# A change to a kernel

A Trainium2 kernel in Tile. Each change is traced through the code before it is run; then its result is given, and at the end why.

## The inputs

From the reference program:

~~~python
D_MODEL = 1024
BATCH = 1
SEQ = 512
DEPTH = 2
HEAD_DIM = 64
GROUP_HEADS = 4
GROUP_WIDTH = GROUP_HEADS * HEAD_DIM
N_GROUPS = 4
D_MIX = N_GROUPS * GROUP_WIDTH
NSA_HEADS = GROUP_HEADS
GDN_HEADS = GROUP_HEADS
MLSTM_HEADS = GROUP_HEADS
CMP_STRIDE = 16
CMP_BLOCK = 2 * CMP_STRIDE
CMP_HIDDEN = 256
SLC_BLOCK = 64
N_SLC = 16
N_LOCAL_SLC = 2
WINDOW = 512
Q_BLOCK = 128
FORCE = 1e6
N_BUCKETS = 32
MAX_DISTANCE = 128
SC_WIDTH = 3
GDN_CONV = 4
GDN_CHUNK = 64
MLSTM_CHUNK = 64
D_FF = 2816
N_SUBLAYERS = 3
EPS = 1e-6
D_IN = sum(s for _, s in IN_LAYOUT)
D_MIX_2 = D_MODEL
D_SGU = D_MIX_2 // 2
SGU_GROUPS = 4
SGU_GROUP_DIM = D_SGU // SGU_GROUPS
CHUNK = 128
D_ATTN = D_MIX_2 - D_SGU
N_HEADS = 4
HEAD_DIM_2 = D_ATTN // N_HEADS // 2
V_HEAD_DIM = 2 * HEAD_DIM_2
ROT_DIM = HEAD_DIM_2 // 4
ROPE_THETA = 500000.0
CONV_WIDTH = 3
D_IN_2 = 2 * D_SGU + 3 * D_ATTN
_first_inputs = second_inputs
_narrow_inputs = second_inputs
_drawn_inputs = setup_inputs
def setup_inputs(seed=0):
    out = dict(first_inputs(seed))
    for name, value in second_inputs(seed + 1).items():
        if name != "x":
            out[name + "_2"] = value
    return out
def setup_inputs(seed=0):
    import zlib
    import numpy as np
    out = dict(_drawn_inputs(seed))
    spreads = {}
    factors = {'q_norm_g': 8.0,
     'k_norm_g': 8.0,
     'gdn_norm_g': 8.0,
     'mlstm_norm_g': 8.0,
     'mix_norm_g': 2.828,
     'lambda_q1_2': 4.917,
     'lambda_k1_2': 3.483}
    for name, (base, spread) in spreads.items():
        noise = np.random.default_rng([zlib.crc32(name.encode()), seed]).standard_normal(out[name].shape)
        drawn = base * np.exp(spread * noise) if base else spread * noise
        out[name] = jnp.asarray(drawn.astype(out[name].dtype))
    for name, factor in factors.items():
        out[name] = (out[name] * factor).astype(out[name].dtype)
    return out
~~~

## The kernel

This version passes the check below. Parts that the changes do not touch are left out, as marked.

~~~python
import math
from contextlib import ExitStack
import numpy as np
import concourse.bass as bass
import concourse.tile as tile
from concourse import mybir
from concourse._compat import with_exitstack
F32 = mybir.dt.float32
R = mybir.dt.float32r
I32 = mybir.dt.int32
AF = mybir.ActivationFunctionType
ALU = mybir.AluOpType
AX = mybir.AxisListType
PSUM = bass.MemoryType.PSUM
L, T, D, F = 2, 512, 1024, 2816
NF = F // 128
# ... lines 17 to 39 stand in the diff
LK = 3
FULL = slice(0, T)
SPLIT = (slice(0, T // 2), slice(T // 2, T))
# ... lines 43 to 45 left out
LAMBDA_INIT = [0.8 - 0.6 * float(np.exp(-0.3 * l)) for l in range(L)]
def _layout(parts):
    at, n = {}, 0
    for name, w in parts:
        at[name] = (n, w)
# ... lines 51 to 63 stand in the diff
def _constants():
    c = np.zeros((128, NCONST), np.float32)
    def put(name, a):
        s, w = CONST[name]
# ... lines 68 to 76 stand in the diff
    put("posS", np.where(v < u, 0.0, NEG))
    put("m1", ((u // 2 == v // 2) & (u % 2 == 1) & (v % 2 == 0)))
# ... lines 79 to 112 left out
def body(ctx: ExitStack, tc: tile.TileContext, a, out, stages=None):
    nc = tc.nc
    V, S, P, PE = nc.vector, nc.scalar, nc.gpsimd, nc.tensor
    if stages is None:
        stages = []
# ... lines 118 to 121 left out
        stages += [("final", 0)]
    SETS = {AF.Ln: LNEXP, AF.Exp: LNEXP, AF.Silu: SILU, AF.Sin: SILU, AF.Gelu_apprx_tanh: GELU}
    tab_now = {"set": None, "load": None, "uses": []}
    def after(ins, names):
# ... lines 126 to 131 stand in the diff
            after(ld.ins, tab_now["uses"])
            tab_now.update(set=s, load=ld.ins.name, uses=[])
    def act(dst, src, f, **kw):
        s = SETS.get(f)
        if s is not None:
            table(s)
        r = S.activation(dst, src, f, **kw)
        if s is not None:
            after(r.ins, [tab_now["load"]])
            tab_now["uses"].append(r.ins.name)
        return r
    const = ctx.enter_context(tc.tile_pool(name="const", bufs=1))
    acts = ctx.enter_context(tc.tile_pool(name="acts", bufs=1))
    wraw = ctx.enter_context(tc.tile_pool(name="wraw", bufs=3))
    wsp = ctx.enter_context(tc.tile_pool(name="wsp", bufs=WB))
    ps = ctx.enter_context(tc.tile_pool(name="ps", bufs=1, space=PSUM))
    def pt(name="p"):
        return ps.tile([128, 512], F32, name=name, tag="ps", bufs=8 - PD)
    def pd(name="p"):
        return ps.tile([128, 512], F32, name=name, tag="pd", bufs=PD)
    def tt(name="t", dt=F32):
        return acts.tile([128, T], dt, name=name, tag="t", bufs=NT)
    xs = [tt("x") for _ in range(8)]
    xd = ctx.enter_context(tc.tile_pool(name="xd", bufs=1, space=bass.MemoryType.DRAM))
# ... lines 156 to 159 left out
    cst = const.tile([128, NCONST], F32, name="cst")
    def K(name):
        s, w = CONST[name]
        return cst[:, s : s + w]
    def C(name, i, n=1):
# ... lines 165 to 171 stand in the diff
    V.memset(eps, EPS)
    sel = const.tile([128, 8], R, name="sel")
# ... lines 174 to 185 stand in the diff
    for j in range(2):
        act(cond[:, j * T : j * T + T], cbc[j], AF.Silu)
    have = {}
    mod = const.tile([128, 144], F32, name="mod")
    V.memset(mod, 0.0)
    gcol = const.tile([128, 8], F32, name="gcol")
    scol = const.tile([128, 8], F32, name="scol")
    gate = const.tile([128, 8], F32, name="gate")
    units = []
    def add_w(ap, subs):
        units.append((ap, subs))
    def add_ada(l, i):
        units.append((a["ada"][l, i], ("ada", l, i)))
    ada_l = [0, 0]
    def ada_until(l, n):
        while ada_l[l] < n:
# ... lines 202 to 208 stand in the diff
                    add_w(w13[l, f], [(0, 1024), (1024, 1024)])
                if f > 2 and ada and ada_l[ada[0]] < ada[1]:
                    ada_until(ada[0], min(ada[1], ada_l[ada[0]] + ada[2][f % 2]))
            n = (k1 - k0) // 2 * 128
            for d in range(8):
                add_w(w2[l, d][:, k0 * 128 : k1 * 128], [(0, n), (n, n)])
    for st, l in stages:
        if st == "ffn1":
            if stages[0] == (st, l):
# ... lines 218 to 225 stand in the diff
        if st == "mix":
            ada_until(l, 24)
            i, cut = 0, SLOT["T"]
            while i < NSLOT or cut is not None:
# ... lines 230 to 236 stand in the diff
                i += n
            ada_until(l, 36)
            for u in range(4):
                add_w(a["w_out"][l, u], [(0, 1024), (1024, 1024)])
# ... lines 241 to 253 left out
    RB = 3
    raws = {}
    state = {"u": 0, "s": 0}
    ready = []
    def load(i):
        if i < len(units):
            src = units[i][0]
            t = wraw.tile([128, 2048], F32, name="raw", tag="raw")
            if len(src.shape) == 3:
                n = src.shape[1] * src.shape[2]
                nc.sync.dma_start(t[:, :n].rearrange("p (a n) -> p a n", a=src.shape[1]), src)
            else:
                nc.sync.dma_start(t[:, : src.shape[1]], src)
            raws[i] = t
    def split_one():
# ... lines 269 to 288 left out
        if done:
# ... lines 290 to 292 left out
            load(u + RB)
        return True
    def pump(n=2):
# ... lines 296 to 308 stand in the diff
        pump(min(2, WB - held))
        return w[:, 0], w[:, 1]
    def mm3(o, w, c, rhs, k, start, stop, sl=FULL):
        wh, wl = w
        ah, al = rhs[k]
        c = slice(c * 128, c * 128 + 128)
        PE.matmul(o[:, sl], wh[:, c], ah[:, sl], start=start, stop=False)
        PE.matmul(o[:, sl], wh[:, c], al[:, sl], start=False, stop=False)
        PE.matmul(o[:, sl], wl[:, c], ah[:, sl], start=False, stop=stop)
    def split(t):
        hi = tt("hi", R)
        S.copy(hi, t)
        lo = t.bitcast(R)
        V.tensor_sub(lo, t, hi.bitcast(F32))
        return hi, lo
    def hilo(src, bias=None):
        hi, lo = tt("hi", R), tt("lo", R)
        if bias is None:
            S.copy(hi, src)
            V.tensor_sub(lo, src, hi.bitcast(F32))
        else:
            act(hi, src, AF.Identity, bias=bias)
            V.scalar_tensor_tensor(lo, src, bias, hi.bitcast(F32), op0=ALU.add, op1=ALU.subtract)
        return hi, lo
    sums = {}
    def sum_sq(d, sl=FULL):
        if d == 0:
            sums["s"] = tt("ss")
            act(sums["s"], xs[0][:, :], AF.Square)
        else:
            q = tt("sq")
            act(q[:, sl], xs[d][:, sl], AF.Square)
            V.tensor_add(sums["s"][:, sl], sums["s"][:, sl], q[:, sl])
    def rstd_of(src_ps, n, dst):
        act(dst, src_ps, AF.Ln, bias=eps, scale=1.0 / n)
        act(dst, dst, AF.Exp, scale=-0.5)
    def x_rstd(sl):
        p = pt()
        PE.matmul(p[:, sl], ones, sums["s"][:, sl], start=True, stop=True)
        r = tt("rstd")
        rstd_of(p[:, sl], D, r[:, sl])
        return r
    def scale_shift(l, s, c=slice(0, 8)):
        m = mod[:, l * 72 + s * 24 :]
        b = C("ada_b", l * 72 + s * 24, 24)
        c2 = slice(c.start + 8, c.stop + 8)
        V.tensor_add(scol[:, c], m[:, c], b[:, c])
        V.scalar_tensor_tensor(gcol[:, c], m[:, c2], 1.0, b[:, c2], op0=ALU.add, op1=ALU.add)
        V.tensor_mul(gcol[:, c], gcol[:, c], C("norm_g", (l * 3 + s) * 8, 8)[:, c])
    def norm_begin(st, l):
        nm = {"h": [(tt("hi", R), tt("lo", R)) for _ in range(0 if st in ("final", "raw") else 8)], "sc": None}
# ... lines 360 to 366 left out
    def h_part(nm, r, k, u, sl):
        h_u(nm, r, k, u, sl)
        h_hl(nm, k, u, sl)
    def h_u(nm, r, k, u, sl):
        V.scalar_tensor_tensor(u, xs[k][:, sl], nm["gc"][:, k : k + 1], r[:, sl], op0=ALU.mult, op1=ALU.mult)
    def h_hl(nm, k, u, sl):
# ... lines 373 to 413 stand in the diff
        if f != 1.0:
            V.tensor_scalar(gate, gate, f, None, op0=ALU.mult)
    def x_add(p, d, gated, sl=FULL):
        if gated:
# ... lines 418 to 424 stand in the diff
            n = nk // nw
            for i in range(k0, k1):
                k = order[i]
                mm3(p, ws[k // n], k % n, rhs, k, i == 0, i == nk - 1, sl)
        lead = []
# ... lines 430 to 447 left out
        nm = norm_begin(*nxt)
        with tc.manual_schedule(engines=ORD):
# ... lines 450 to 455 left out
        A, B = SPLIT
        ws = [[take() for _ in range(nw)] for d in range(2)]
# ... lines 458 to 517 left out
    def ffn(l, sub, gated, h, pre, nxt, first, hook):
        for hi, (k0, k1) in enumerate(HALVES):
            nk = k1 - k0
            gs = []
            early = []
            for f in range(k0, k1):
# ... lines 524 to 532 stand in the diff
                    pr = [pre.pop(0) if pre else project(h) for _ in range(2)]
                if gated:
                    s = tt("s")
                    act(s, pr[0], AF.Silu)
# ... lines 537 to 565 left out
    def tok_project(h, n, wide=False):
        def mm(p, i, k, w):
            q, c = slice(i * 128, i * 128 + 128), slice(k % 2 * n, k % 2 * n + n)
            PE.matmul(p[:, :n], h[k][0][:, q], w[0][:, c], start=k == 0, stop=False)
            PE.matmul(p[:, :n], h[k][1][:, q], w[0][:, c], start=False, stop=False)
            PE.matmul(p[:, :n], h[k][0][:, q], w[1][:, c], start=False, stop=k == 7)
        if wide:
            t = [pt() for _ in range(4)]
            for u in range(4):
                w = next_w()
                for k in (2 * u, 2 * u + 1):
                    for i in range(4):
                        mm(t[i], i, k, w)
                if TY & 1:
                    yield None
            for p in t:
                yield p
            return
        ws = [next_w(j + 1) for j in range(4)]
        for i in range(4):
            p = pd()
            for k in range(8):
                mm(p, i, k, ws[k // 2])
                if k == 3:
                    yield None
            yield p
    t5 = {}
    def t5_prep():
        tb = const.tile([128, 4, 256], F32, name="tb")
        tcb = const.tile([128, 4, 4, 32], F32, name="tcb")
        P.memset(tcb, NEG)
        with tc.tile_pool(name="t5d", bufs=1, space=bass.MemoryType.DRAM) as dp:
# ... lines 598 to 604 stand in the diff
                p = pt("pt5")
                PE.matmul(p[0:4, :], tab, oh[0:33, :], start=True, stop=True)
                S.copy(rv[0:4, :], p[0:4, :])
                nc.sync.dma_start(dr[:, :, j * 512 : (j + 1) * 512], rv[0:4, None, :].to_broadcast([4, 128, 512]))
# ... lines 609 to 626 left out
    def bcol(c, n):
        return c[:, :, None].to_broadcast([128, c.shape[1], n])
    def bmat(m, n):
        return m[:, None, :].to_broadcast([128, n, m.shape[1]])
    def v4(p):
        return p.rearrange("p (a b) -> p a b", a=4)
    def weave(gens):
        gens = [[g, n] for g, n in gens]
        while gens:
            for e in list(gens):
                for _ in range(e[1]):
                    try:
                        next(e[0])
                    except StopIteration:
                        gens.remove(e)
                        break
    def masked_min(o, p, n, add, f, m):
        b = min(n, 256)
        V.tensor_tensor_reduce(o[:, n - b :], p[:, n - b : n], add[:, 256 - b :], scale=f, scalar=-NEG, op0=ALU.add,
                               op1=ALU.min, accum_out=m)
        if n > b:
            V.tensor_tensor_reduce(o[:, : n - b], p[:, : n - b], K("cneg")[:, 0:1].to_broadcast([128, n - b]), scale=f,
                                   scalar=m, op0=ALU.add, op1=ALU.min, accum_out=m)
# ... lines 650 to 671 stand in the diff
            q = tt("hq")
            V.scalar_tensor_tensor(q, src[p], gcols[:, p : p + 1], r, op0=ALU.mult, op1=ALU.mult)
            y[k0 + p] = hilo(q)
    def mix(l, h, pre, nxt):
        set_gate(l, 1, 1.0)
        have = {}
        y = [None] * 8
        spill = []
        for d in range(8):
            spill.append(xd.tile([128, T], F32, name="xd", tag=f"x{d}"))
            nc.sync.dma_start(spill[d], xs[d])
            xs[d] = None
        bi = lambda p, m: C("b_in", l * NSLOT + SLOT[p] + m)
# ... lines 685 to 689 left out
        def bank(i):
            c = BANKS[i]
            return pd() if c == "d" or c == "y" and "y" in have else pt()
        def proj():
            if pre:
                have["p"] = pre.pop(0)
                yield
                return
            w = next_w()
            p = pd()
            for k in range(8):
                mm3(p, w, k, h, k, k == 0, k == 7)
                if k == 3:
# ... lines 703 to 718 stand in the diff
                act(e, e, AF.Exp, scale=-1.0)
                act(e, e, AF.Ln, bias=1.0)
# ... lines 721 to 733 stand in the diff
                aq.append(t)
# ... lines 735 to 756 stand in the diff
                t = tt("dqk")
                if m < 2:
                    act(t, have["p"], AF.Identity, bias=bi("Q", m))
# ... lines 760 to 763 left out
        def dense_z():
# ... lines 765 to 777 left out
        def dense_s():
# ... lines 779 to 785 left out
            for m in range(2):
# ... lines 787 to 790 left out
                yb.append(t)
            cc = None
            for m in range(2):
                yield from proj()
# ... lines 795 to 819 stand in the diff
            have["sg"] = sg
            z, t, gc, rs_ = tt("z"), tt("t"), tt("gc"), tt("rs")
            P.memset(rs_, 1.0)
            P.memset(rs_[0:64].rearrange("p (c t) -> p c t", t=64)[:, :, 0:1], 0.0)
            P.memset(rs_[64:128].rearrange("p (c t) -> p c t", t=128)[:, :, 0:1], 0.0)
            V.tensor_scalar(z, scal, C("xb", l), K("sgn"), op0=ALU.add, op1=ALU.mult)
# ... lines 826 to 843 left out
            def put(dst, src, o0, o1):
                S.copy(dst[o0 : o0 + 4, :], src)
                V.tensor_sub(dst[o1 : o1 + 4, :], src, dst[o0 : o0 + 4, :].bitcast(F32))
# ... lines 847 to 884 left out
            gw = const.tile([128, 4, 8], F32, name="gw")
# ... lines 886 to 891 left out
        def gdn():
# ... lines 893 to 909 left out
            def tile_gen(tt_):
# ... lines 911 to 918 left out
                X, DT = E[:, 0:256], E[:, 256:512]
                V.tensor_sub(h4(x), h4(p), bcol(tcol[:, tt_, 1, :], 64))
                V.tensor_add(h4(DT), h4(x), bmat(K("negT"), 4))
                V.scalar_tensor_tensor(h4(X), h4(x), -1.0, bmat(K("posS"), 4), op0=ALU.mult, op1=ALU.add)
# ... lines 923 to 944 left out
                V.tensor_mul(h4(PT), h4(A), bmat(K("m1"), 4))
                V.tensor_sub(h4(Tm), bmat(K("i64"), 4), h4(PT))
# ... lines 947 to 970 left out
                be = const.tile([128, 4], F32, name="be", bufs=2)
# ... lines 972 to 1011 left out
            have["conv"] = None
            for q in range(2):
                p = pt()
                PE.matmul(p, sel_pair(0, q), R2, start=True, stop=True)
# ... lines 1016 to 1023 stand in the diff
                    c = 2 * tl + par
# ... lines 1025 to 1039 stand in the diff
                            PE.matmul(pu[:, q * 128 : q * 128 + 128], kdu[tl][pr, q * 128 : q * 128 + 128],
                                      vn[pr, q * 128 : q * 128 + 128], start=True, stop=True)
# ... lines 1042 to 1062 stand in the diff
            dqk, vt = have["dqk"], have["vt"]
            dq, dk = dqk[0:2], dqk[2:4]
            R1, R2, R3, tcol, gw = have["rows"]
# ... lines 1066 to 1076 left out
            for tl in range(4):
# ... lines 1078 to 1096 left out
                for e in range(2):
                    V.tensor_mul(v4(X)[:, e::2, :], v4(pp[e])[:, 0:2, :], v4(X)[:, e::2, :])
                s, sn = v22(st[tl % 2]), v22(st[(tl + 1) % 2])
                po, pe = bank(7), bank(7)
# ... lines 1101 to 1107 stand in the diff
                yield
                if tl < 3:
                    p = bank(6)
# ... lines 1111 to 1113 left out
                    for q in range(2):
                        for j in range(2):
                            hs = slice(64 * j, 64 * j + 64)
                            g = gw[hs, 2 + q, tl : tl + 1]
                            V.scalar_tensor_tensor(sn[hs, q, 0, hs], s[hs, q, 0, hs], g, p3[hs, q, hs], op0=ALU.mult,
                                                   op1=ALU.add)
                            V.scalar_tensor_tensor(sn[hs, q, 1, hs], s[hs, q, 1, hs], g,
                                                   p3[hs, q, 128:129].to_broadcast([64, 64]), op0=ALU.mult, op1=ALU.add)
                    yield
# ... lines 1123 to 1130 stand in the diff
                act(ab, ab, AF.Ln)
                act(ab, ab, AF.Exp, scale=-1.0)
                for q in range(2):
                    V.tensor_mul(dq[q][:, ts], po4[:, q, 0, :], ab[:, q, :])
# ... lines 1135 to 1141 stand in the diff
            (aq, kvc), vt = have["aq"], have["vt"]
# ... lines 1143 to 1166 stand in the diff
            kvp = []
            for j in range(2):
# ... lines 1169 to 1232 left out
            V.scalar_tensor_tensor(kc, kc, C("kn", l), kq, op0=ALU.mult, op1=ALU.mult)
# ... lines 1234 to 1315 left out
            for q in range(2):
                for br in range(2):
# ... lines 1318 to 1322 left out
                    if len(fly) > DEPTH:
                        av(*fly.pop(0))
                        yield
# ... lines 1326 to 1334 stand in the diff
        h = None
        for d in range(8):
            xs[d] = tt("x")
            nc.sync.dma_start(xs[d], spill[d])
        return out_phase(1, 8, y, True, nxt, KORD, LATE)
    rope = {}
    def rope_prep():
# ... lines 1342 to 1348 left out
        for dst, off, add in ((S_, 0.0, 0.0), (C_, 0.25, math.pi / 2)):
# ... lines 1350 to 1363 left out
        rope["c"], rope["s"] = C_, S_
    def mix2(l, h, pre, nxt):
        y = [None] * 8
# ... lines 1367 to 1379 stand in the diff
        nc.sync.dma_start(bs, a["sgu_b"][l])
        V.tensor_mul(v4(ws), v4(ws), bmat(K("tril"), 4))
        swap = [(i + 8) % 16 if i < 16 else i for i in range(32)]
        def proj():
            if pre:
                have["p"] = pre.pop(0)
                yield
                return
            w = next_w()
            p = pd()
            for k in range(8):
                mm3(p, w, k, h, k, k == 0, k == 7)
                if k == 3:
                    yield
            have["p"] = p
            yield
        def rotated():
# ... lines 1397 to 1403 stand in the diff
        def dense2():
# ... lines 1405 to 1418 left out
            for hd in range(4):
                qs, kh, kl = [tt("qs", R), tt("qs", R)], [tt("kh", R), tt("kh", R)], tt("kl", R)
# ... lines 1421 to 1424 left out
                for j in range(2):
                    own, other = slice(64 * j, 64 * j + 64), slice(64 - 64 * j, 128 - 64 * j)
# ... lines 1427 to 1433 stand in the diff
                    va = []
                    for p in tok_project(h, 512):
                        if p is not None:
# ... lines 1437 to 1533 left out
    lead = fm == "ffn1"
# ... lines 1535 to 1545 left out
    for i, (st, l) in enumerate(stages):
# ... lines 1547 to 1563 left out
def _pack(i):
    z = np.zeros
    f32 = np.float32
    arr = {}
    w_in, b_in = i["w_in"], i["b_in"]
    idx = np.full(NSLOT * 128, -1)
    def put(t, r, src):
# ... lines 1571 to 1594 stand in the diff
    wp[:, :, ok] = w_in[:, :, idx[ok]]
    bp[:, ok] = b_in[:, idx[ok]]
# ... lines 1597 to 1603 stand in the diff
    def up(w):
# ... lines 1605 to 1609 left out
        arr[n] = np.stack([up(w) for w in i[s]])
    for n, s in (("f1w2", "ffn1_w2"), ("f2w2", "ffn2_w2"), ("w_down", "w_down_2")):
        arr[n] = np.stack([down(w) for w in i[s]])
# ... lines 1613 to 1636 left out
    xb, al = z((128, L), f32), z((128, L), f32)
# ... lines 1638 to 1656 left out
    lam = np.stack([i["lambda_q1_2"], i["lambda_q2_2"], i["lambda_k1_2"], i["lambda_k2_2"]], 1)
# ... lines 1658 to 1675 left out
~~~

## The check

Each version is built for the chip and then run in the instruction-level simulator with its race detector on. The run must end, and the outputs must be finite and agree with the reference within bounds. A version can fail by a data race, a semaphore race, a deadlock, NaN or inf, wrong values, a read of memory that it has not written, or a refusal by the build. The simulator fills memory that was never written with NaN and refuses most reads of bytes that still belong to an earlier tile. Tile gives a tile its slot at its first write; tiles of one tag take their slots in the order in which the code first writes them, while other ready work may be reordered; a deadlock over slots is found when the kernel is built.

## Change 1, to the kernel above

~~~diff
--- before.py
+++ after.py
@@ -17,23 +17,22 @@
 HALVES = ((0, 12), (12, 22))
 EPS = 1e-6
 NEG = -1e30
-NT = 59
-ORDER = "CTNQZS"
-PARTS = {"C": 7, "S": 6, "Z": 4, "Q": 4, "N": 5, "T": 0}
+NT = 60
+ORDER = 'cdTNQZS'
+PARTS = {"c": 3, "d": 3, "S": 6, "Z": 4, "Q": 4, "N": 4, "T": 0}
 SLOT = {p: sum(PARTS[q] for q in ORDER[: ORDER.index(p)]) for p in ORDER}
-NSLOT = 26
-PACE = (1, 2, 2, 1, 2, 1)
-WPRE = 2
-WORD = "drgmn"
+NSLOT = sum(PARTS.values())
+NTOK = 412
+PACE = (2, 3, 2, 1, 2, 2, 2)
 HALF = 2
 TY = 2
 STEPS2 = (1, 1)
-STEPS = (1, 2, 1)
-KORD = (4, 5, 6, 7, 0, 1, 2, 3)
-LATE = 2
+STEPS = (1, 1, 1)
+KORD = (6, 7, 4, 5, 2, 3, 0, 1)
+LATE = 4
 BANKS = "yyyssssssssss"
 DEPTH = 1
-GATE_M = ("dqk", "vt")
+GATE_M = ('dqk', 'vt', 'built')
 GATE_N = ("aq", "vt")
 WB = 5
 PD = 3
@@ -51,13 +50,13 @@
         n += w
     return at, n
 COLS, NCOLS = _layout([
-    ("norm_g", 48), ("ada_b", 144), ("b_in", 52), ("xb", 2), ("alog", 2), ("qn", 2), ("kn", 2),
+    ("norm_g", 48), ("ada_b", 144), ("b_in", 48), ("xb", 2), ("alog", 2), ("qn", 2), ("kn", 2),
     ("gdn_g", 2), ("ml_g", 2), ("mix_g", 8), ("sc_w", 12), ("gdn_w", 48), ("pos", 64), ("t5", 4),
     ("attn_n", 16), ("ffn_n", 16), ("fin_n", 8), ("sgu_g", 8), ("subln", 2), ("cw", 264), ("cb", 88),
     ("lam", 8),
 ])
 CONST, NCONST = _layout([
-    ("ident", 128), ("blk64", 128), ("i64", 64), ("negT", 64), ("posS", 64), ("m1", 64), ("m2", 64),
+    ("ident", 128), ("i64", 64), ("negT", 64), ("posS", 64), ("m1", 64), ("m2", 64),
     ("m4", 64), ("m8", 64), ("m16", 64), ("m32", 64), ("negL", 128), ("cneg", 256), ("tril", 128), ("rsgn", 1),
     ("sgn", 1), ("invf", 1), ("sumq", 32), ("cmask", 128), ("sel", 8),
 ])
@@ -68,9 +67,7 @@
         c[: a.shape[0], s : s + w] = a.reshape(a.shape[0], w)
     p = np.arange(128)[:, None]
     f = np.arange(128)[None, :]
-    same = (p // 64) == (f // 64)
     put("ident", (p == f))
-    put("blk64", same)
     u, v = p % 64, np.arange(64)[None, :]
     put("i64", (u == v))
     put("negT", np.where(v >= u, 0.0, NEG))
@@ -126,6 +123,14 @@
         for n in names:
             tc.add_manual_dep(ins, n, mybir.DependencyInfo(mybir.DependencyClass.NoSync, mybir.DependencyReason.DATA),
                               reason="act table")
+    anchor = {"n": None}
+    def later(r):
+        if anchor["n"] is not None:
+            if r.ins.engine == anchor["n"].ins.engine:
+                after(r.ins, [anchor["n"].ins.name])
+            else:
+                after(r.ins, tab_now["uses"][-1:])
+        return r
     def table(s):
         if s != tab_now["set"]:
             ld = S.preload_act_table_set(s)
@@ -165,7 +170,10 @@
         s, _ = COLS[name]
         return cols[:, s + i : s + i + n]
     ident = K("ident")
-    blk64 = K("blk64")
+    blk64 = const.tile([128, 128], F32, name="blk64")
+    V.memset(blk64, 0.0)
+    for j in range(2):
+        V.memset(blk64[64 * j : 64 * j + 64, 64 * j : 64 * j + 64], 1.0)
     ones = const.tile([128, 128], F32, name="ones")
     V.memset(ones, 1.0)
     eps = const.tile([128, 1], F32, name="eps")
@@ -174,12 +182,16 @@
     def sel_head(b, h, n=128):
         return sel[:, b * 4 + h : b * 4 + h + 1].to_broadcast([128, n])
     selp = const.tile([128, 4, 2, 64], R, name="selp")
+    def load_cst():
+        if "cst" not in have:
+            have["cst"] = True
+            tc.keep_in_program_order(nc.sync.dma_start(cst, a["const"]))
     def load_const():
         if "const" not in have:
             have["const"] = True
-            nc.sync.dma_start(cst, a["const"])
-            S.copy(sel, K("sel"))
-            S.copy(selp, K("sel").rearrange("p (a b) -> p a b", b=2)[:, :, :, None].to_broadcast([128, 4, 2, 64]))
+            load_cst()
+            later(S.copy(sel, K("sel")))
+            later(S.copy(selp, K("sel").rearrange("p (a b) -> p a b", b=2)[:, :, :, None].to_broadcast([128, 4, 2, 64])))
     def sel_pair(b, p):
         return selp[:, 2 * b + p].rearrange("p a b -> p (a b)")
     cond = const.tile([128, D], F32, name="cond")
@@ -202,7 +214,7 @@
             add_ada(l, ada_l[l])
             ada_l[l] += 1
     def plan_ffn(w13, w2, l, ada=None):
-        lead = len(units) == 10 and stages[0][0] == "ffn1"
+        lead = len(units) == 8 and stages[0][0] == "ffn1"
         for k0, k1 in HALVES:
             for f in range(k0, k1):
                 if f > 1 or not lead:
@@ -218,8 +230,6 @@
                 for j in range(4):
                     add_ada(l, j)
                     add_ada(l, 4 + j)
-                    if j < 2:
-                        add_w(a["f1w13"][l, j], [(0, 1024), (1024, 1024)])
                 ada_l[l] = 8
             ada_until(l, 8)
             plan_ffn(a["f1w13"], a["f1w2"], l, (l, 36, (2, 1)))
@@ -230,7 +240,7 @@
                 if cut is not None and i >= cut:
                     cut = None
                     for v in range(2):
-                        add_w(a["w_tok"][l][:, v * 1536 : (v + 1) * 1536], [(0, 768), (768, 768)])
+                        add_w(a["w_tok"][l][:, v * 4 * NTOK : (v + 1) * 4 * NTOK], [(0, 2 * NTOK), (2 * NTOK, 2 * NTOK)])
                     continue
                 n = min(2, (NSLOT if cut is None else cut) - i)
                 add_w(a["w_in"][l, i : i + n].rearrange("a p n -> p a n"), [(j * 1024, 1024) for j in range(n)])
@@ -296,13 +306,27 @@
         while len(ready) < n:
             if not split_one():
                 break
-    for i in range(2):
-        load(i)
     for d in range(8):
         nc.sync.dma_start(xs[d], a["x"][:, d, :])
     nc.sync.dma_start(cols, a["cols"])
-    for i in range(2, RB):
+    early = []
+    def load_early(j):
+        t = [tt("ew") for _ in range(4)]
+        for i in range(4):
+            nc.sync.dma_start(t[i], a["f1w13"][stages[0][1], j][:, i * 512 : i * 512 + 512])
+        early.extend((t[0:2], t[2:4]))
+    def split_early():
+        t = early.pop(0)
+        w = wsp.tile([128, 2, 1024], R, name="w", tag="w")
+        for i in range(2):
+            c = slice(i * 512, i * 512 + 512)
+            S.copy(w[:, 0, c], t[i])
+            P.tensor_sub(w[:, 1, c], t[i], w[:, 0, c].bitcast(F32))
+        ready.append(w)
+    for i in range(RB):
         load(i)
+        if i == 1 and stages[0][0] == "ffn1":
+            load_early(0)
     def next_w(held=1):
         pump(1)
         w = ready.pop(0)
@@ -373,41 +397,69 @@
         hi, lo = nm["h"][k]
         if nm["sc"] is None:
             tab_now["uses"].append(S.copy(hi[:, sl], u).ins.name)
-            V.tensor_sub(lo[:, sl], u, hi[:, sl].bitcast(F32))
+            return V.tensor_sub(lo[:, sl], u, hi[:, sl].bitcast(F32))
         else:
             b = nm["sc"][:, k : k + 1]
             tab_now["uses"].append(act(hi[:, sl], u, AF.Identity, bias=b).ins.name)
-            V.scalar_tensor_tensor(lo[:, sl], u, b, hi[:, sl].bitcast(F32), op0=ALU.add, op1=ALU.subtract)
+            return V.scalar_tensor_tensor(lo[:, sl], u, b, hi[:, sl].bitcast(F32), op0=ALU.add, op1=ALU.subtract)
     def norm_part(nm, sl):
         r = x_rstd(sl) if nm["gc"] is not None else None
         if not nm["h"]:
-            for k in range(8):
-                if r is not None:
-                    V.scalar_tensor_tensor(xs[k][:, sl], xs[k][:, sl], nm["gc"][:, k : k + 1], r[:, sl], op0=ALU.mult, op1=ALU.mult)
-                nc.sync.dma_start(out[:, k, sl], xs[k][:, sl])
+            if r is None:
+                for k in range(8):
+                    nc.sync.dma_start(out[:, k, sl], xs[k][:, sl])
+                return
+            for k in range(0, 8, 2):
+                o = tt("o").rearrange("p (a b) -> p a b", a=2)
+                for j in range(2):
+                    V.scalar_tensor_tensor(o[:, j], xs[k + j][:, sl], nm["gc"][:, k + j : k + j + 1], r[:, sl], op0=ALU.mult, op1=ALU.mult)
+                nc.sync.dma_start(out[:, k : k + 2, sl], o)
             return
         for k in range(8):
             if k % 2 == 0:
                 u = tt("u")
             h_part(nm, r, k, u[:, SPLIT[k % 2]], sl)
+    ORD = {mybir.EngineType.PE, mybir.EngineType.Activation, mybir.EngineType.DVE, mybir.EngineType.Pool}
     def first_norm(st, l):
-        for d in range(8):
-            sum_sq(d)
         if st != "ffn1":
+            for d in range(8):
+                sum_sq(d)
             pump(2)
             nm = norm_begin(st, l)
             for sl in SPLIT:
                 norm_part(nm, sl)
             return nm["h"], []
-        r = x_rstd(FULL)
-        nm = {"h": [], "gc": gcol, "sc": scol}
-        for j in range(4):
-            while state["u"] < (2, 5, 8, 10)[j]:
+        with tc.manual_schedule(engines=ORD):
+            for d in range(8):
+                sum_sq(d)
+            r = x_rstd(FULL)
+            nm = {"h": [], "gc": gcol, "sc": scol}
+            for _ in range(2):
                 split_one()
-            scale_shift(l, 0, slice(2 * j, 2 * j + 2))
-            for k in (2 * j, 2 * j + 1):
-                nm["h"].append((tt("hi", R), tt("lo", R)))
-                h_part(nm, r, k, tt("u"), FULL)
+            load_early(1)
+            for j in range(4):
+                scale_shift(l, 0, slice(2 * j, 2 * j + 2))
+                if j == 0:
+                    split_early()
+                u = []
+                for k in (2 * j, 2 * j + 1):
+                    nm["h"].append((tt("hi", R), tt("lo", R)))
+                    u.append(tt("u"))
+                    h_u(nm, r, k, u[-1], FULL)
+                if 0 < j < 3:
+                    split_one()
+                if j == 1:
+                    load_cst()
+                for k in (2 * j, 2 * j + 1):
+                    anchor["n"] = h_hl(nm, k, u[k % 2], FULL)
+                if j == 0:
+                    split_one()
+                if j < 2:
+                    split_early()
+                if j == 1:
+                    split_early()
+                if j < 3:
+                    split_one()
         return nm["h"], []
     def set_gate(l, s, f):
         V.tensor_add(gate, mod[:, l * 72 + s * 24 + 16 : l * 72 + s * 24 + 24], C("ada_b", l * 72 + s * 24 + 16, 8))
@@ -418,7 +470,6 @@
             V.scalar_tensor_tensor(xs[d][:, sl], p[:, sl], gate[:, d : d + 1], xs[d][:, sl], op0=ALU.mult, op1=ALU.add)
         else:
             V.tensor_add(xs[d][:, sl], p[:, sl], xs[d][:, sl])
-    ORD = {mybir.EngineType.PE, mybir.EngineType.Activation, mybir.EngineType.DVE, mybir.EngineType.Pool}
     def out_phase(nw, nk, rhs, gated, nxt, order=None, late=0):
         order = order or list(range(nk))
         def mms(p, ws, sl, k0=0, k1=nk):
@@ -524,9 +575,11 @@
                 if first and f == 0:
                     ws = [next_w(j + 1) for j in range(4)]
                     early = [pt() for _ in range(4)]
-                    for k in range(8):
-                        for j in range(4):
-                            mm3(early[j], ws[j], k, h, k, k == 0, k == 7)
+                    for k0 in range(0, 8, 2):
+                        for j0 in (0, 2):
+                            for k in (k0, k0 + 1):
+                                for j in (j0, j0 + 1):
+                                    mm3(early[j], ws[j], k, h, k, k == 0, k == 7)
                 if len(early) > 1:
                     pr, early = early[:2], early[2:]
                 else:
@@ -598,7 +651,7 @@
             dr = dp.tile([4, 128, 1024], F32, name="dr")
             tab = const.tile([33, 4], F32, name="tab")
             V.memset(tab, NEG)
-            V.tensor_copy(tab[0:32, :], C("t5", 0, 4)[0:32, :])
+            later(V.tensor_copy(tab[0:32, :], C("t5", 0, 4)[0:32, :]))
             for j in range(2):
                 oh, rv = tt("oh"), tt("rv")
                 nc.sync.dma_start(oh[0:33, :], a["onehot"][:, j * 512 : (j + 1) * 512])
@@ -650,22 +703,29 @@
     def a2(t):
         return t.rearrange("p (a b) -> p a b", a=2)
     def head_out(src, gcol, mul, y, k0):
+        e = []
         for p in range(2):
-            q = tt("hq")
-            act(q, src[p], AF.Square)
+            e.append(tt("hq"))
+            act(e[p], src[p], AF.Square)
+        yield
+        for p in range(2):
             pr = pt()
-            PE.matmul(pr, blk64, q, start=True, stop=True)
-            r = tt("hr")
-            rstd_of(pr, 64, r)
+            PE.matmul(pr, blk64, e[p], start=True, stop=True)
+            rstd_of(pr, 64, e[p])
+        for p in range(2):
+            r = e[p]
             V.scalar_tensor_tensor(r, src[p], gcol, r, op0=ALU.mult, op1=ALU.mult)
             V.tensor_mul(r, r, mul[p])
             y[k0 + p] = hilo(r)
     def pair_out(src, gcols, y, k0):
+        e = [tt("hq"), tt("hq")]
+        for p in range(2):
+            act(e[p], src[p], AF.Square)
+        V.tensor_add(e[0], e[0], e[1])
+        yield
         pr = pt()
-        for p in range(2):
-            q = tt("hq")
-            act(q, src[p], AF.Square)
-            PE.matmul(pr, ones, q, start=p == 0, stop=p == 1)
+        PE.matmul(pr, ones, e[0], start=True, stop=True)
+        e = None
         r = tt("hr")
         rstd_of(pr, 256, r)
         for p in range(2):
@@ -703,16 +763,12 @@
                     yield
             have["p"] = p
             yield
-        def dense_c():
-            scal = tt("scal")
-            yield from proj()
-            act(scal, have["p"], AF.Identity, bias=bi("C", 0))
-            have["scal"] = scal
-            cqkv = []
-            for m in range(6):
+        def dense_c(p, m0):
+            cqkv = have.setdefault("cqkv", [])
+            for m in range(m0, m0 + 3):
                 yield from proj()
                 raw, t = tt("raw"), tt("cv")
-                act(raw, have["p"], AF.Identity, bias=bi("C", 1 + m))
+                act(raw, have["p"], AF.Identity, bias=bi(p, m - m0))
                 conv(t, raw, lambda i: C("gdn_w", (l * 4 + i) * 6 + m), 4)
                 e = tt("e")
                 V.tensor_scalar(e, t, -80.0, None, op0=ALU.max)
@@ -721,13 +777,14 @@
                 act(e, e, AF.Exp, scale=-1.0)
                 V.tensor_mul(t, t, e)
                 cqkv.append(t)
-            have["conv"] = cqkv
+            if len(cqkv) == 6:
+                have["conv"] = have.pop("cqkv")
         def dense_n():
             yield from proj()
             kvc = tt("kvc")
             act(kvc, have["p"], AF.Identity, bias=bi("N", 0))
             aq = []
-            for m in range(4):
+            for m in range(3):
                 yield from proj()
                 t = tt("aq")
                 act(t, have["p"], AF.Identity, bias=bi("N", 1 + m))
@@ -735,22 +792,30 @@
             have["aq"] = (aq, kvc)
         def dense_t():
             brow = tt("brow")
-            nc.sync.dma_start(brow[:, 0:384], a["b_tok"][l])
-            vt = []
-            for p in tok_project(h, 384, TY > 0):
+            nc.sync.dma_start(brow[:, 0:NTOK], a["b_tok"][l])
+            vt, scal = [], None
+            for p in tok_project(h, NTOK, TY > 0):
                 if p is not None:
                     t = tt("vt")
                     P.memset(t[:, 0:260].rearrange("p (a b) -> p a b", a=2)[:, :, 128:130], 1.0)
                     V.tensor_add(t[:, 0:260].rearrange("p (a b) -> p a b", a=2)[:, :, 0:128], a2(p[:, 0:256]),
                                  a2(brow[:, 0:256]))
+                    if scal is None:
+                        scal = tt("scal")
+                        P.memset(scal, 0.0)
+                    sc = v4(scal)[:, len(vt), :]
+                    V.tensor_add(sc[:, 0:16], p[:, 384:400], brow[:, 384:400])
+                    V.tensor_add(sc[:, 32:128].rearrange("p (a b) -> p a b", a=3)[:, :, 0:4],
+                                 p[:, 400:412].rearrange("p (a b) -> p a b", a=3),
+                                 brow[:, 400:412].rearrange("p (a b) -> p a b", a=3))
                     V.tensor_add(t[:, 384:512], p[:, 256:384], brow[:, 256:384])
                     vt.append(t)
                 if TY < 2 or p is None:
                     yield
-            have["vt"] = vt
+            have["vt"], have["scal"] = vt, scal
         def dense_q():
             kb = const.tile([128, 2], F32, name="kb")
-            V.tensor_scalar(kb, C("b_in", l * NSLOT + SLOT["Q"] + 2, 2), 0.125, None, op0=ALU.mult)
+            later(V.tensor_scalar(kb, C("b_in", l * NSLOT + SLOT["Q"] + 2, 2), 0.125, None, op0=ALU.mult))
             dqk = []
             for m in range(4):
                 yield from proj()
@@ -795,25 +860,28 @@
                 V.scalar_tensor_tensor(yb[m], have["p"], bi("S", 4 + m), yb[m], op0=ALU.add, op1=ALU.mult)
             have["yb"] = yb
         def dense():
-            part = {"C": dense_c, "S": dense_s, "Z": dense_z, "Q": dense_q, "T": dense_t, "N": dense_n}
+            part = {"c": lambda: dense_c("c", 0), "d": lambda: dense_c("d", 3), "S": dense_s, "Z": dense_z, "Q": dense_q, "T": dense_t, "N": dense_n}
             for p, n in zip(ORDER, PACE):
                 for _ in part[p]():
                     for _ in range(n):
                         yield
             have["y"] = True
-            pump(WPRE)
-            pair_out(have["yb"], C("mix_g", l * 4 + 2, 2), y, 2)
+            pump(2)
+            yield from pair_out(have["yb"], C("mix_g", l * 4 + 2, 2), y, 2)
             have["yb"] = None
             yield
         def rows():
             while "scal" not in have:
                 yield
-            scal = have["scal"]
+            st = have.pop("scal")
             sg = const.tile([128, 4, 16], F32, name="sgate")
             p = pt()
             for i in range(4):
-                PE.transpose(p[:, i * 128 : (i + 1) * 128], scal[:, i * 128 : (i + 1) * 128], ident)
-            V.tensor_scalar(sg, v4(p)[:, :, 0:16], -80.0, None, op0=ALU.max)
+                PE.transpose(p[:, i * 128 : (i + 1) * 128], st[:, i * 128 : (i + 1) * 128], ident)
+            scal = tt("scalT")
+            S.copy(scal, p)
+            V.tensor_scalar(sg, v4(st)[:, :, 0:16], -80.0, None, op0=ALU.max)
+            st = None
             act(sg, sg, AF.Exp, scale=-1.0)
             V.tensor_scalar(sg, sg, 1.0, None, op0=ALU.add)
             V.reciprocal(sg, sg)
@@ -1016,8 +1084,8 @@
                 V.tensor_mul(cq[q], cq[q], p)
             yield
             st = [tt(f"gs{i}") for i in range(2)]
-            for t in st:
-                P.memset(t, 0.0)
+            P.memset(st[0], 0.0)
+            P.memset(st[1], 0.0)
             for tl in range(4):
                 po = bank(0)
                 for par in range(2):
@@ -1025,15 +1093,18 @@
                     pr = slice(64 * par, 64 * par + 64)
                     s, sn = a2(st[c % 2][:, 0:256]), a2(st[(c + 1) % 2][:, 0:256])
                     tk = slice(c * 64, c * 64 + 64)
-                    pv = bank(1)
-                    for q in range(2):
-                        PE.matmul(pv[pr, q * 128 : q * 128 + 128], wT[tl][:, q * 128 + 64 * par : q * 128 + 64 * par + 64],
-                                  s[:, q, :], start=True, stop=True)
-                    vn = tt("vn")
-                    V.tensor_sub(vn[pr, 0:256], kdu[tl][pr, 256:512], pv[pr, 0:256])
-                    if c < 7:
-                        V.tensor_mul(sn, s, bcol(gw[:, 0:2, c], 128))
-                    yield
+                    if c:
+                        pv = bank(1)
+                        for q in range(2):
+                            PE.matmul(pv[pr, q * 128 : q * 128 + 128],
+                                      wT[tl][:, q * 128 + 64 * par : q * 128 + 64 * par + 64], s[:, q, :], start=True, stop=True)
+                        vn = tt("vn")
+                        V.tensor_sub(vn[pr, 0:256], kdu[tl][pr, 256:512], pv[pr, 0:256])
+                        if c < 7:
+                            V.tensor_mul(sn, s, bcol(gw[:, 0:2, c], 128))
+                        yield
+                    else:
+                        vn = kdu[0][:, 256:512]
                     if c < 7:
                         pu = bank(2)
                         for q in range(2):
@@ -1042,21 +1113,25 @@
                         pu4 = a2(pu[:, 0:256])
                         for j in range(2):
                             hs = slice(64 * j, 64 * j + 64)
-                            V.tensor_add(sn[hs, :, hs], sn[hs, :, hs], pu4[hs, :, hs])
+                            if c:
+                                V.tensor_add(sn[hs, :, hs], sn[hs, :, hs], pu4[hs, :, hs])
+                            else:
+                                V.tensor_copy(sn[hs, :, hs], pu4[hs, :, hs])
                     for q in range(2):
                         o = po[:, q * 128 + 64 * par : q * 128 + 64 * par + 64]
-                        PE.matmul(o, s[:, q, :], cq[q][:, tk], start=True, stop=False, skip_group_check=True)
+                        if c:
+                            PE.matmul(o, s[:, q, :], cq[q][:, tk], start=True, stop=False, skip_group_check=True)
                         for j in range(2):
                             hd = 2 * q + j
                             PE.matmul(o[64 * j : 64 * j + 64, :], vn[pr, hd * 64 : hd * 64 + 64],
-                                      Q[tl][pr, hd * 64 : hd * 64 + 64], start=False,
+                                      Q[tl][pr, hd * 64 : hd * 64 + 64], start=c == 0,
                                       stop=j == 1, skip_group_check=True)
                     yield
                 for q in range(2):
                     S.copy(cq[q][:, tl * 128 : tl * 128 + 128], po[:, q * 128 : q * 128 + 128])
             while len(have.get("zs", ())) < 2:
                 yield
-            head_out(cq, C("gdn_g", l), have["zs"], y, 4)
+            yield from head_out(cq, C("gdn_g", l), have["zs"], y, 4)
         def mlstm():
             while any(g not in have for g in GATE_M):
                 yield
@@ -1101,7 +1176,7 @@
                 for q in range(2):
                     PE.matmul(pe[:, q * 128 : q * 128 + 128], sel_pair(1, q), R3[:, ts], start=True, stop=True)
                 po4 = v22(po)
-                for q in range(2):
+                for q in range(2 if tl else 0):
                     for b in range(2):
                         PE.matmul(po4[:, q, b, :], s[:, q, b, :], qw[q][:, ts], start=q + b == 0, stop=False,
                                   skip_group_check=True)
@@ -1123,8 +1198,8 @@
                 for b in range(2):
                     for i in range(4):
                         hs = slice(64 * (i % 2), 64 * (i % 2) + 64)
-                        PE.matmul(po4[hs, i // 2, b, :], ones[:, 0:64] if b else vtp[:, i // 2, hs], v4(X)[:, i, :], start=False,
-                                  stop=i == 3, skip_group_check=True)
+                        PE.matmul(po4[hs, i // 2, b, :], ones[:, 0:64] if b else vtp[:, i // 2, hs], v4(X)[:, i, :],
+                                  start=tl == 0 and b == 0 and i < 2, stop=i == 3, skip_group_check=True)
                 ab = a2(tt("ab")[:, 0:256])
                 act(ab, po4[:, :, 1, :], AF.Abs)
                 V.tensor_max(ab, ab, a2(pe[:, 0:256]))
@@ -1135,7 +1210,7 @@
                 yield
             while len(have.get("so", ())) < 2:
                 yield
-            head_out(dq, C("ml_g", l), have["so"], y, 6)
+            yield from head_out(dq, C("ml_g", l), have["so"], y, 6)
         def nsa():
             while any(g not in have for g in GATE_N):
                 yield
@@ -1143,24 +1218,28 @@
             sg = have["sg"]
             qs, ks = [], []
             gq = const.tile([128, 2], F32, name="gq")
-            V.tensor_scalar(gq[:, 0:1], C("qn", l), 0.125, None, op0=ALU.mult)
-            V.tensor_copy(gq[:, 1:2], C("kn", l))
-            for m in range(4):
+            later(V.tensor_scalar(gq[:, 0:1], C("qn", l), 0.125, None, op0=ALU.mult))
+            later(V.tensor_copy(gq[:, 1:2], C("kn", l)))
+            for m in range(3):
                 q = tt("sq")
                 act(q, aq[m], AF.Square)
                 p = pt()
                 PE.matmul(p, blk64, q, start=True, stop=True)
                 rstd_of(p, 64, q)
                 V.scalar_tensor_tensor(aq[m], aq[m], gq[:, m // 2 : m // 2 + 1], q, op0=ALU.mult, op1=ALU.mult)
-                if m < 2:
-                    for e in range(2):
-                        own, other = slice(64 * e, 64 * e + 64), slice(64 - 64 * e, 128 - 64 * e)
+                for e in range(2):
+                    own, other = slice(64 * e, 64 * e + 64), slice(64 - 64 * e, 128 - 64 * e)
+                    if m < 2:
                         t = tt("qs", R)
                         S.copy(t[own, :], aq[m][own, :])
                         V.tensor_sub(t[other, :], aq[m][own, :], t[own, :].bitcast(F32))
                         qs.append(t)
-                else:
-                    ks.append(hilo(aq[m]))
+                    else:
+                        hi, lo = tt("hi", R), tt("lo", R)
+                        for d in (own, other):
+                            S.copy(hi[d, :], aq[m][own, :])
+                            V.tensor_sub(lo[d, :], aq[m][own, :], hi[own, :].bitcast(F32))
+                        ks.append((hi, lo))
                 aq[m] = None
                 yield
             kv16 = kvc.rearrange("p (n j) -> p j n", j=16)
@@ -1326,9 +1405,9 @@
             while fly:
                 av(*fly.pop(0))
                 yield
-            pair_out(ya, C("mix_g", l * 4, 2), y, 0)
+            yield from pair_out(ya, C("mix_g", l * 4, 2), y, 0)
         gens = {"d": (dense(), 1), "r": (rows(), 1), "g": (gdn(), STEPS[0]), "m": (mlstm(), STEPS[1]), "n": (nsa(), STEPS[2])}
-        weave([gens[g] for g in WORD])
+        weave([gens[g] for g in "drgmn"])
         for k in range(8):
             assert y[k] is not None
         have.clear()
@@ -1367,13 +1446,13 @@
         if not rope:
             rope_prep()
         lamt = const.tile([128, 8], F32, name="lamt")
-        V.tensor_mul(lamt[:, 0:2], C("lam", l * 4, 2), C("lam", l * 4 + 2, 2))
+        later(V.tensor_mul(lamt[:, 0:2], C("lam", l * 4, 2), C("lam", l * 4 + 2, 2)))
         p = pt()
         PE.matmul(p[:, 0:2], ones, lamt[:, 0:2], start=True, stop=True)
         act(lamt[:, 2:4], p[:, 0:2], AF.Exp)
         V.tensor_sub(lamt[:, 4:5], lamt[:, 3:4], lamt[:, 2:3])
         V.tensor_scalar(lamt[:, 4:5], lamt[:, 4:5], -LAMBDA_INIT[l], None, op0=ALU.add)
-        V.tensor_scalar(lamt[:, 5:6], C("subln", l), 1.0 - LAMBDA_INIT[l], None, op0=ALU.mult)
+        later(V.tensor_scalar(lamt[:, 5:6], C("subln", l), 1.0 - LAMBDA_INIT[l], None, op0=ALU.mult))
         have = {}
         ws, bs = tt("ws"), tt("bs")
         nc.sync.dma_start(ws, a["sgu_w"][l])
@@ -1397,7 +1476,7 @@
             t, r = tt("qk"), tt("rt")
             S.copy(t, have["p"])
             V.stream_shuffle(r, t, swap)
-            P.tensor_mul(r, r, rope["s"])
+            V.tensor_mul(r, r, rope["s"])
             V.tensor_mul(t, t, rope["c"])
             V.tensor_add(t, t, r)
             return t
@@ -1427,7 +1506,7 @@
                     S.copy(qs[j][own, :], q[own, :])
                     V.tensor_sub(qs[j][other, :], q[own, :], qs[j][own, :].bitcast(F32))
                     S.copy(kh[j][own, :], k[own, :])
-                    V.tensor_copy(kh[j][other, :], k[own, :])
+                    S.copy(kh[j][other, :], k[own, :])
                     V.tensor_sub(kl[own, :], k[own, :], kh[j][own, :].bitcast(F32))
                 have[hd] = (qs, kh, kl)
                 if hd == 1:
@@ -1571,24 +1650,19 @@
         idx[t * 128 + r : t * 128 + r + len(src)] = src
     ar = np.arange
     sl = lambda p, m: SLOT[p] + m
-    put(sl("C", 0), 0, 2188 + ar(4))
-    put(sl("C", 0), 4, 640 + ar(12))
-    put(sl("C", 0), 32, 2192 + ar(4))
-    put(sl("C", 0), 64, 3220 + ar(4))
-    put(sl("C", 0), 96, 3224 + ar(4))
-    put(sl("C", 1), 0, 1420 + ar(768))
+    put(sl("c", 0), 0, 1420 + ar(384))
+    put(sl("d", 0), 0, 1804 + ar(384))
     put(sl("S", 0), 0, 908 + ar(256))
     put(sl("S", 2), 0, 1164 + ar(256))
     put(sl("S", 4), 0, 652 + ar(256))
     put(sl("N", 0), 0, 256 + ar(128))
     put(sl("N", 1), 0, ar(256))
-    for r in (0, 64):
-        put(sl("N", 3), r, 384 + ar(64))
-        put(sl("N", 4), r, 512 + ar(64))
+    put(sl("N", 3), 0, 384 + ar(64))
+    put(sl("N", 3), 64, 512 + ar(64))
     put(sl("Z", 0), 0, 2196 + ar(256))
     put(sl("Z", 2), 0, 3228 + ar(256))
     put(sl("Q", 0), 0, 2452 + ar(512))
-    tok = np.concatenate([2964 + ar(256), 448 + ar(64), 576 + ar(64)])
+    tok = np.concatenate([2964 + ar(256), 448 + ar(64), 576 + ar(64), 2188 + ar(4), 640 + ar(12), 2192 + ar(4), 3220 + ar(8)])
     wp = z((L, D, NSLOT * 128), f32)
     bp = z((L, NSLOT * 128), f32)
     ok = idx >= 0
@@ -1597,7 +1671,7 @@
     arr["w_in"] = np.stack([_tile_w(wp[l]).reshape(NSLOT, 128, 1024) for l in range(L)])
     ktok = lambda w: w.reshape(8, 128, -1).transpose(1, 0, 2).reshape(128, -1)
     arr["w_tok"] = np.stack([ktok(w_in[l][:, tok]) for l in range(L)])
-    arr["b_tok"] = np.stack([np.broadcast_to(b_in[l][tok], (128, 384)) for l in range(L)])
+    arr["b_tok"] = np.stack([np.broadcast_to(b_in[l][tok], (128, NTOK)) for l in range(L)])
     pair = lambda w: _tile_w(w).reshape(-1, 2, 128, w.shape[0]).transpose(0, 2, 1, 3).reshape(-1, 128, 2 * w.shape[0])
     arr["w_out"] = np.stack([pair(w) for w in i["w_out"]])
     arr["w_out2"] = np.stack([pair(w) for w in i["w_out_2"]])
~~~

### Trace

1. The hunks in order.
   - Constants: `NT` 59 to 60, `ORDER`/`PARTS`/`PACE`, `KORD`, `LATE`, `GATE_M`. Layout: `b_in` 48, `blk64` moved from `cst` to its own tile.
   - `later`/`anchor` ordering edges, and `load_cst`.
   - Ada and ffn planning; `w_tok` units of 4*412 columns.
   - Early weights through tag "t" (`load_early`, `split_early`).
   - Final output in pairs; `first_norm` under `manual_schedule`; reordered early matmuls in `ffn`.
   - `head_out`/`pair_out` become generators.
   - `dense_c` split in two; `dense_n` with 3 `aq` parts; `dense_t` also makes `scal`; `rows` transposes it.
   - gdn and mlstm skip their first-state matmuls; nsa key split; mix2 engine swaps; host packing.

2. Do the slots add up? `PARTS` sums to 3+3+6+4+4+4+0 = 24, so `b_in` needs 2*24 = 48. `ORDER` has seven letters and `PACE` seven numbers. `SLOT["T"]` is 6. Planning takes i = 0, 2, 4, cuts at 6, adds two token units, then runs 6 to 24 in pairs. Consumption is c, d (six projections), T, then N, Q, Z, S (eighteen). They agree.

3. Token weights: a row is 8*412 = 3296 and a half is 1648, under the 2048 of the raw tile. The subs are 824, under 1024. `k % 2 * n` reads 0:412 and 412:824. The output `p[:, :412]` fits one 512-float bank. Four `pt` tiles fit the five banks of tag "ps".

4. Do the scalar columns land where the old ones did? `tok` holds 384 old columns, then 2188+4 and 640+12 at 384:400, 2192+4 at 400:404, and 3220+8 at 404:412. `sc[:, 0:16]` takes the first sixteen. The 3-by-32 view puts four each at 32, 64 and 96. The old packing had the same positions (3224 at 96). `P.memset(scal, 0.0)` covers the gaps, so the transpose reads written data. `len(vt)` is 0 to 3 because the append comes later. `sg` reads tokens directly and equals the old transposed form. DVE reads one PSUM input and one SBUF input, which is legal.

5. Weights at the start. Units 0..7 are ada 0,4,1,5,2,6,3,7, and `lead` tests for 8. `first_norm` splits 2, then in j=0 two more (u=4), j=1 two (6), j=2 two (8). j=1 needs ada 1 and 5, j=2 needs 2 and 6, j=3 needs 3 and 7: each is met. `split_early` runs twice in j=0 and twice in j=1. `load_early(0)` and `load_early(1)` supply exactly four entries, each two 512-column tiles. `ready` gets f0 low, f0 high, f1 low, f1 high, the old order. Four `w` tiles fit `WB` = 5. GpSimd touches only SBUF in `P.tensor_sub`.

6. Can the added edges form a cycle? `after` names the DVE `anchor`, already issued, or the last ACT use, also issued. `r` comes later in each case, so edges point backwards. `load_cst` precedes `load_const`, and both use the outer `have`, which mix does not clear.

7. `ffn` now has an inner `for k0 in range(0, 8, 2)` that shadows the half's `k0`. `nk` and `range(k0, k1)` are already evaluated. In half 0 the value becomes 6 after f=0. Does later code read it? The printed lines do not; the rest is left out. Each early group itself sees k 0 to 7 ascending, start on 0 and stop on 7.

8. gdn, c=0. The state is zero, so `vn = kdu[0][:, 256:512]` equals the old difference. `sn` is `st[1]`, cleared by memset, then its diagonal blocks are copied from `pu`. At c=1 `tensor_mul` writes all of `st[0][:, 0:256]`. For `po`, j=0 and j=1 start on different quadrant pairs. q=1's start clears bits over q=0's columns, but the Trainium skill's PSUM page says only bits are cleared, not data, and q=0 gets no more additions there. At c=1 the first matmul starts anew and the j matmuls add before q=1 starts. Middle trip c=4 and last trip c=7 keep the old path, c=7 without the update.

9. mlstm, tl=0. Start is true for b=0, i=0 (partitions 0:64) and i=1 (64:128). i=2 and i=3 write q=1 columns whose bits are clear, so they overwrite. b=1 columns are also clear. No second start erases a live sum. For tl=1..3 the state matmul starts at q+b=0 as before.

10. nsa keys. m=2 holds the keys of the two branches `br` in its halves. For e=0, `hi[own]` is written before `lo[own]`, and `lo[other]` reads `aq[own]` and `hi[own]`, both on partitions 0:64. For e=1 own is 64:128. Both give a duplicated key, matching the old packing of rows 0 and 64. `gq[:, 1:2]` serves m=2.

11. `head_out` reuses `e[p]`: matmul reads the square, then Ln overwrites it, an access dependency that is tracked. No `pt` is held over a yield. `pair_out` sums two squares before `ones`, the same total. All printed callers use `yield from`. `GATE_M` waits for 'built', whose setter is not printed; a missing setter would spin the weave.

12. The final output `o` is [128,2,256] and `out[:, k:k+2, sl]` has the same shape. `blk64` gets memset 0 and two 64-square blocks before use. `KORD` is a permutation; its late tail of four covers y[2], y[3], y[0], y[1].

13. Space: "t" 60*2048 = 122880, raw 24576, w 40960: 188416. `cst` is 1387 columns, 5548 B; `cols` 838, 3352 B. `cond` 4096, `selp` 2048, `ones` and `blk64` 1024, `mod` 576, `tb` 4096, `tcb` 2048 bring 211204. Small printed tiles with 32-byte rounding bring about 211970, against about 212,800. About 850 bytes stay for left-out tiles such as `tcol`. Growth from the passing version is close to 2 KiB. The total cannot be completed, so a refusal stays possible.

14. Slots of tag "t": early tiles add eight at a time when few others live, and one slot is added. mix holds `scal` for a shorter time and one fewer `aq`. The early squares in `head_out` hold two slots over a yield. The full live count rests on left-out lines.

15. No printed line gives a fault. The riskiest new access is the changed PSUM start in mlstm, closed by `start=tl == 0 and b == 0 and i < 2`. Open remain the narrow SBUF space, 'built', the shadowed `k0` and slot pressure. The forecast is a pass, with a build refusal or deadlock as the main alternatives.

Verdict before the run: it passes the check (chance of passing: 77 in 100).

### Result

The version passed the check.

## Why change 1 passed

A near version was refused by the build:

~~~text
ValueError: I-25430: Engine Pool is invalid for TensorScalarPtr instruction. Must be DVE. A scalar_tensor_tensor runs only on the Vector engine (DVE), and the compiler refuses the program. Use nc.vector.scalar_tensor_tensor
  line 617, in ffn: return out_phase(2, nk, gs, gated, nxt)
  line 506, in out_phase: return seam(nm, mms, nw, gated)
  line 526, in seam: norm_part(nm, sl)
  line 419, in norm_part: (P if k == 2 else V).scalar_tensor_tensor(o[:, j], xs[k + j][:, sl], nm["gc"][:, k + j : k + j + 1],
~~~

From that version to this one (the hunks that bear on the fault; 6 others are left out):

~~~diff
--- before.py
+++ after.py
@@ -417,6 +413,5 @@
                 o = tt("o").rearrange("p (a b) -> p a b", a=2)
                 for j in range(2):
-                    (P if k == 2 else V).scalar_tensor_tensor(o[:, j], xs[k + j][:, sl], nm["gc"][:, k + j : k + j + 1],
-                                                              r[:, sl], op0=ALU.mult, op1=ALU.mult)
+                    V.scalar_tensor_tensor(o[:, j], xs[k + j][:, sl], nm["gc"][:, k + j : k + j + 1], r[:, sl], op0=ALU.mult, op1=ALU.mult)
                 nc.sync.dma_start(out[:, k : k + 2, sl], o)
             return
~~~

The near version was refused because its `norm_part` chose `(P if k == 2 else V).scalar_tensor_tensor(...)`. At `k == 2` both trips of `j` placed the operation on Pool. The message states the deciding rule: a `scalar_tensor_tensor` runs only on DVE. This is a builder refusal, and nothing about it depends on timing. The passing version writes `V.scalar_tensor_tensor(o[:, j], xs[k + j][:, sl], ...)` for k = 0, 2, 4 and 6, so all eight operations per slice are on the Vector engine. The new GpSimd arithmetic in this change is `P.tensor_sub(w[:, 1, c], t[i], ...)`, which is a plain two-tensor operation on SBUF tiles.

Within the change, the values could most easily break at the dropped first-state matmuls. In mlstm, `start=tl == 0 and b == 0 and i < 2` gives one start to each half of the partitions. Every other column then finds its bit clear and overwrites, as the PSUM page of the Trainium skill describes. In gdn, `start=c == 0` makes each of the four matmuls over `q` and `j` a start; the starts of `q` = 1 clear only bits, not data, over the finished columns of `q` = 0. Both hold by the code and that page, and the simulator pass agrees. The near version's run stopped at the build, so it tests neither of them.

On a chip. No chip run of this version is shown, and a pass in the simulator leaves that open.

The trace in hindsight. The forecast was right. Steps 8 and 9 carried it: they showed that the new PSUM starts erase no sum still in use.

Step 13 is false at "`cols` 838, 3352 B": the printed widths sum to 798, or 3192 B. Its "211204" should be 211044, and its rounded 211970 falls to about 211810, leaving about 1,000 bytes.

Step 12 checked the shape of `o` but not the engine of its writer, the very point on which the near version was refused.

Steps 7, 11, 13 and 14 rested on left-out lines. The pass settles these doubts: the shadowed `k0` does no harm, 'built' is set, the space suffices, and the build finds no deadlock over slots.

To carry over. When a change rewrites or moves elementwise work in a kernel that shares it between Vector and GpSimd, check each operation's name against its engine; a `scalar_tensor_tensor` sent to Pool even for one loop index is refused by the build.
